# A change to a kernel

A Trainium2 kernel in Tile. Each change is traced through the code before it is run; then its result is given, and at the end why.

## The inputs

From the reference program:

~~~python
D_MODEL = 1024
BATCH = 1
SEQ = 1024
DEPTH = 2
DEC_BATCH = 8
DEC_SEQ = 8
PAST_LEN = 8192
PAGE_SIZE = 128
N_MIXERS = 2
N_CONV_LAYERS = (DEPTH + 1) // 2
N_RWKV_LAYERS = DEPTH // 2
CONV_WIDTH = 31
CONV_STATE = CONV_WIDTH - 1
RWKV_HEAD = 64
RWKV_HEADS = D_MODEL // RWKV_HEAD
DECAY_LORA = 64
AAA_LORA = 64
MV_LORA = 32
GATE_LORA = 160
LNX_EPS = 64e-5
MEM_LEN = 256
XA_HEADS = 4
XA_HEAD_DIM = D_MODEL // XA_HEADS
D_FF = 4 * D_MODEL
RMS_EPS = 1e-6
LN_EPS = 1e-5
L2_EPS = 1e-12
kernel_name = 'hybrid_conformer_rwkv7_memxattn_step'
_first_inputs = setup_inputs
_narrow_inputs = setup_inputs
~~~

The reference program's inputs, by name, type and shape:

~~~text
x_prompt: float32 [1, 1024, 1024]
x_sample: float32 [8, 8, 1024]
mem_prompt: float32 [1, 256, 1024]
cache_mem_k: float32 [2, 8, 256, 4, 256]
cache_mem_v: float32 [2, 8, 256, 4, 256]
state_conv: float32 [1, 8, 30, 1024]
state_shift: float32 [1, 8, 1024]
state_wkv: float32 [1, 8, 16, 64, 64]
norm_g: float32 [2, 3, 1024]
final_g: float32 [1024]
cv_w_in: float32 [1, 1024, 2048]
cv_b_in: float32 [1, 2048]
cv_w_dw: float32 [1, 31, 1024]
cv_b_dw: float32 [1, 1024]
cv_ln_g: float32 [1, 1024]
cv_ln_b: float32 [1, 1024]
cv_w_out: float32 [1, 1024, 1024]
cv_b_out: float32 [1, 1024]
rw_mix: float32 [1, 6, 1024]
rw_w_r: float32 [1, 1024, 1024]
rw_w_k: float32 [1, 1024, 1024]
rw_w_v: float32 [1, 1024, 1024]
rw_w_o: float32 [1, 1024, 1024]
rw_w0: float32 [1, 1024]
rw_w1: float32 [1, 1024, 64]
rw_w2: float32 [1, 64, 1024]
rw_a0: float32 [1, 1024]
rw_a1: float32 [1, 1024, 64]
rw_a2: float32 [1, 64, 1024]
rw_v0: float32 [0, 1024]
rw_v1: float32 [0, 1024, 32]
rw_v2: float32 [0, 32, 1024]
rw_g1: float32 [1, 1024, 160]
rw_g2: float32 [1, 160, 1024]
rw_k_k: float32 [1, 1024]
rw_k_a: float32 [1, 1024]
rw_r_k: float32 [1, 16, 64]
rw_lnx_g: float32 [1, 1024]
rw_lnx_b: float32 [1, 1024]
xa_w_q: float32 [2, 1024, 1024]
xa_w_kv: float32 [2, 1024, 2048]
xa_w_o: float32 [2, 1024, 1024]
mlp_w_up: float32 [2, 1024, 4096]
mlp_w_down: float32 [2, 4096, 1024]
~~~

## The kernel

This version passes the check below. Parts that the changes do not touch are left out, as marked.

~~~python
import math
from contextlib import ExitStack
import concourse.bass as bass
import concourse.tile as tile
from concourse import mybir
F32 = mybir.dt.float32
I32 = mybir.dt.int32
F32R = mybir.dt.float32r
AF = mybir.ActivationFunctionType
ALU = mybir.AluOpType
AX = mybir.AxisListType
PSUM = bass.MemoryType.PSUM
DRAM = bass.MemoryType.DRAM
ADD, SUB, MUL, MAX = ALU.add, ALU.subtract, ALU.mult, ALU.max
P = 128
D = 1024
NC8 = D // P
SEQ = 1024
NSEQ = 8
DSEQ = 8
NT = SEQ + NSEQ * DSEQ
PARTS = [(0, 512, [(0, 256), (256, 256)]), (512, 576, [(0, 288), (288, 288)])]
# ... lines 23 to 28 left out
L2_MIN = 1e-24
DECAY = math.exp(-0.5)
GUESS, STEPS = float(0x5F376908), (1.5008789, 1.5000006)
VEC = {}
# ... lines 33 to 36 left out
    VEC[_n] = (_off, _w)
    _off += _w
NVEC = _off
CON = {}
# ... lines 41 to 44 left out
    CON[_n] = (_off, _w)
# ... lines 46 to 52 left out
class Stream:
# ... lines 54 to 60 left out
    def pool(self, ctx, name, bufs=1, **k):
        return ctx.enter_context(self.tc.tile_pool(name=self.name + name, bufs=bufs, reuse_waits="tile", side=self.side, **k))
# ... lines 63 to 66 left out
        self.bufs = TMP.get(self.name + name, TMP[self.name])
        self.ps = self.pool(ctx, "ps" + name, space=PSUM)
    def bank(self, tag="d"):
        if tag not in self.banks:
            tag = "d"
        return self.ps.tile([P, 512], F32, tag=tag, name=self.name + "_" + tag, bufs=self.banks[tag])
# ... lines 73 to 77 left out
    def put(self):
        if self.due:
            dst, wt = self.due
            self.nc.sync.dma_start(out=dst, in_=wt[:, 1].bitcast(F32))
            self.due = None
    def load(self, src, cols=1024, rows=P, lo=None, slot=None, share=None):
        self.put()
        if slot is None:
            slot = self.ring[self.turn % len(self.ring)]
            self.turn += 1
        if lo == "whole":
            pool, tag, n = slot
            wt = pool.tile([P, 2, 1024], F32, tag=tag, name="wf", bufs=n)
            self.nc.sync.dma_start(out=wt[:rows, 0, :cols], in_=src)
            return wt
        pool, tag, n = self.raw
        raw = pool.tile([P, 1024], F32, tag=tag, name="raw", bufs=n)
        self.nc.sync.dma_start(out=raw[:rows, :cols], in_=src)
        pool, tag, n = slot
        wt = pool.tile([P, 2, 1024], F32R, tag=tag, name="wt", bufs=n)
        if share is not None and self.part:
            self.nc.scalar.copy(wt[:, 0], raw)
            self.nc.sync.dma_start(out=wt[:, 1].bitcast(F32), in_=share)
            return wt
        self.loads += 1
        if self.every and self.loads % self.every == 0:
            lo = self.nc.gpsimd
        self.split(wt[:rows, 0, :cols], wt[:rows, 1, :cols], raw[:rows, :cols], lo)
        if share is not None:
            self.due = share, wt
        return wt
    def weights(self, srcs):
        return Weights(self, srcs)
    def prod(self, out, terms):
        last = len(terms) - 1
        for i, (wh, wl, mh, ml) in enumerate(terms):
            self.nc.tensor.matmul(out, lhsT=wh, rhs=mh, start=(i == 0), stop=False)
            self.nc.tensor.matmul(out, lhsT=wh, rhs=ml, start=False, stop=False)
            self.nc.tensor.matmul(out, lhsT=wl, rhs=mh, start=False, stop=(i == last))
class Weights:
    def __init__(self, stream, srcs):
        self.stream, self.srcs, self.tiles = stream, list(srcs), []
        self.more(1)
    def more(self, used):
        while self.srcs and len(self.tiles) + used < self.stream.deep:
            self.tiles.append(self.stream.load(*self.srcs.pop(0)))
    def take(self, k):
        while len(self.tiles) < k:
            self.tiles.append(self.stream.load(*self.srcs.pop(0)))
        t, self.tiles = self.tiles[:k], self.tiles[k:]
# ... lines 128 to 131 left out
def body(tc, nc, es, a, o):
    def pool(ctx, name, bufs=1, **k):
        return ctx.enter_context(tc.tile_pool(name=name, bufs=bufs, reuse_waits="tile", **k))
    const = pool(es, "const")
    dram = es.enter_context(tc.tile_pool(name="dram", bufs=1, space=DRAM))
    vec = const.tile([P, NVEC], F32, name="vec")
    nc.sync.dma_start(out=vec, in_=a["vec"])
    def col(name, c):
        off = VEC[name][0] + c
        return vec[:, off:off + 1]
    def con_tile(pool, name):
        off, w = CON[name]
        t = pool.tile([P, w], F32, name="c_" + name, tag="c_" + name)
        nc.sync.dma_start(out=t, in_=a["con"][:, off:off + w])
        return t
    ident = con_tile(const, "ident")
    means = con_tile(const, "means")
    epsv = const.tile([P, 1], F32, name="epsv")
    nc.vector.memset(epsv, LNX_EPS)
    last = const.tile([P, NC8], F32, name="last")
    hist = const.tile([P, NC8, HIST], F32, name="hist")
# ... lines 153 to 158 stand in the diff
    RAW = (rawp, "raw", RAWS)
    xt = [None, None]
    def use_part(ctx, s, name):
        n = PARTS[s.part][1]
        s.use_ring([(s.pool(ctx, "ring" + name), "w", RING.get(s.name + name, 2))])
        hp = s.pool(ctx, "part" + name)
        s.x1 = hp.tile([P, NC8, 1 + n], F32, name="x" + s.name + name)
        s.x = xt[s.part] = s.x1[:, :, 1:]
        s.hp = hp
    def pair(s):
        return [s.hp.tile([P, NC8, PARTS[s.part][1]], F32R, tag=t, name=t + s.name) for t in ("hA", "hB")]
    def load_x(part, src, tiles=None):
        for t0, n in tiles or PARTS[part][2]:
            nc.sync.dma_start(out=xt[part][:, :, t0:t0 + n], in_=src[:, :, t0:t0 + n])
    def rsqrt(pool, v):
        y, t = (pool.tile([P, v.shape[1]], F32, tag=n, name=n, bufs=2) for n in ("ny", "nt"))
        nc.vector.tensor_scalar(out=y.bitcast(I32), in0=v.bitcast(I32), scalar1=-0.5, scalar2=GUESS, op0=MUL, op1=ADD)
        for c in STEPS:
            nc.vector.scalar_tensor_tensor(out=t, in0=y, scalar=-0.5, in1=v, op0=MUL, op1=MUL)
            nc.vector.tensor_mul(t, t, y)
            nc.vector.scalar_tensor_tensor(out=v if c == STEPS[-1] else y, in0=t, scalar=c, in1=y, op0=ADD, op1=MUL)
    def groups(n):
        return [(g, slice(g * P, min(n, g * P + P)), min(n - g * P, P)) for g in range(-(-n // P))]
    def rstd(s, sums, n, eps):
        ps = s.bank("nm")
        v = s.tmp.tile([P, 3], F32, tag="nv", name="nv", bufs=2)
        if n % P:
            nc.gpsimd.memset(v[:, n // P:], 1.0)
        for g, ts, m in groups(n):
            srcs = sums(ts)
            for i, src in enumerate(srcs):
# ... lines 190 to 192 left out
        for g, ts, m in groups(n):
            nc.tensor.matmul(ps[:, P + g * P:P + g * P + m], lhsT=v[:m, g:g + 1].broadcast_to([m, P]), rhs=ident[:m, :m],
# ... lines 195 to 200 left out
    def norm_steps(s, x, gname, g0, emit, tiles):
        for t0, n in tiles:
            acc = s.small("acc")
            for c in range(NC8):
                sq = acc if c == 0 else s.small("sq")
                nc.scalar.activation(sq[:, :n], x[:, c, t0:t0 + n], AF.Square)
                if c:
                    nc.vector.tensor_add(acc[:, :n], acc[:, :n], sq[:, :n])
            yield 3
            rs = rstd(s, lambda ts: [acc[:, ts]], n, RMS_EPS)
            yield 2
            for c in range(NC8):
                emit(c, t0, n, x[:, c, t0:t0 + n], col(gname, g0 + c), rs[:, :n])
# ... lines 214 to 220 left out
    def wide(wt, h, tt, K=8):
        t0, n = tt
        return [(wt[:, 0, k * P:k * P + P], wt[:, 1, k * P:k * P + P], h[0][:, k, t0:t0 + n], h[1][:, k, t0:t0 + n])
                for k in range(K)]
    def gemm(s, weights, h, tiles, evac, last=0):
        for m0, k in [(m, 1) for m in range(NC8 - last)] + [(NC8 - last, last)] * (last > 0):
            wts = weights.take(k)
            for t0, n in tiles:
                for m, wt in enumerate(wts, m0):
                    ps = s.bank()
# ... lines 231 to 238 left out
    def memory(s, h, l):
# ... lines 240 to 248 left out
        for e in range(8):
# ... lines 250 to 252 left out
            sb = s.small("ev")
# ... lines 254 to 257 left out
        for eh in range(2):
            ps = [s.bank() for _ in range(2)]
            for kp in range(4):
                wt, = weights.take(1)
                for mt in range(2):
                    for k in (2 * kp, 2 * kp + 1):
                        lh, ll = (t[:, k, mt * P:mt * P + P] for t in (mh, ml))
# ... lines 265 to 269 left out
            for mt in range(2):
                for h2 in range(2):
                    sb = s.small("ev")
                    nc.scalar.copy(sb[:, :256], ps[mt][:, h2 * 256:h2 * 256 + 256])
                    e0 = eh * 512 + h2 * 256
                    nc.sync.dma_start(out=o["mem_v"][l, mt, :, e0:e0 + 256], in_=sb[:, :256])
                    nc.sync.dma_start(out=kvs[l, 2 * eh + h2, :, 512 + mt * 256:768 + mt * 256], in_=sb[:, :256])
    def convolve(s, cq, part):
        p0, np_, tiles = PARTS[part]
# ... lines 279 to 388 left out
    def conv_out(s, part, h):
        _, np_, tiles = PARTS[part]
        weights = s.weights([(a["cv_w_out"][m], 1024, P) for m in range(8)])
        z = xt[part]
        for t0, n in tiles:
# ... lines 394 to 400 left out
            for c in range(NC8):
                zc = z[:, c, t0:t0 + n]
                nc.vector.tensor_sub(zc, zc, mean[:, :n])
                sq = acc if c == 0 else s.small("sq")
# ... lines 405 to 423 left out
    def attention(s, ap, l, part, h, deep, kv_slot, nmask=1):
        _, np_, tiles = PARTS[part]
# ... lines 426 to 431 left out
        for t0, n in tiles:
# ... lines 433 to 479 left out
        if samples is not None:
            sq = ap.tile([P, NC8, 2, 64], F32R, tag="sq2", name="sq2")
# ... lines 482 to 540 left out
        def s_out(b):
# ... lines 542 to 544 left out
            for hp in range(2):
                vt, = caches.take(1)
                for h2 in range(2):
                    for j in range(2):
                        c0 = j * 512 + h2 * 256
# ... lines 550 to 552 left out
        def s_done():
# ... lines 554 to 558 left out
            for c in range(NC8):
                nc.tensor.transpose(pt[:, c], so[:, c * P:c * P + P], ident[:64, :64])
            s.split(oA[:, :, samples:samples + 64], oB[:, :, samples:samples + 64], pt)
        todo = []
        if samples is not None:
# ... lines 564 to 566 left out
        for hd in range(4):
            kv = s.load(kvs[l, hd], slot=kv_slot)
            for t0 in blocks:
                yield from unit(hd, t0, kv)
                for _ in range(min(per, len(todo))):
# ... lines 572 to 574 left out
        if samples is not None:
# ... lines 576 to 578 left out
    def mlp(s, l, part, h, u):
        x, (_, np_, tiles) = xt[part], PARTS[part]
# ... lines 581 to 584 left out
        for b in range(8):
            for m in range(4):
                wt, = weights.take(1)
                for t0, n in tiles:
                    ps = s.bank()
# ... lines 590 to 597 left out
            for q0 in range(0, 4, k):
                wts = weights.take(k)
                for t0, n in tiles:
                    for q, wt in enumerate(wts, q0):
                        for m2 in range(2):
                            ps = s.bank()
# ... lines 604 to 609 left out
    def projections(s, ctx, part, h):
        p0, np_, tiles = PARTS[part]
        x = xt[part]
        nc.sync.dma_start(out=xs[part], in_=x)
        keep = s.x1
# ... lines 615 to 620 left out
        hp = s.pool(ctx, "pj")
        ks = keep[:, :, 513:].rearrange("p c (b s) -> p c b s", b=NSEQ)
        if part == 0:
            nc.gpsimd.memset(keep[:, :, 0:1], 0.0)
            nc.gpsimd.tensor_copy(last, keep[:, :, np_])
        else:
            s0 = hp.tile([P, NC8, NSEQ], F32, name="s0")
            nc.sync.dma_start(out=s0, in_=a["st_shift"])
            sh = hp.tile([P, NC8, 9], F32, name="sh")
            nc.gpsimd.tensor_copy(keep[:, :, 0], last)
            nc.gpsimd.tensor_copy(sh[:, :, 0:1], keep[:, :, 512:513])
            nc.gpsimd.tensor_copy(sh[:, :, 1:], ks[:, :, :, DSEQ - 1])
            nc.sync.dma_start(out=o["shift"], in_=sh)
# ... lines 634 to 642 stand in the diff
        if part:
            before = hp.tile([P, NC8, NSEQ, DSEQ], F32, name="before")
            for c in range(NC8):
                nc.gpsimd.tensor_copy(before[:, c, :, 1:], ks[:, c, :, :DSEQ - 1])
            nc.gpsimd.tensor_copy(before[:, :, :, 0], s0)
        def mixed(t, i, c, t0, n):
            n1 = min(n, 512 - t0)
            k = i * 8 + c
            nc.scalar.activation(t[:, :n], keep[:, c, 1 + t0:1 + t0 + n], AF.Copy, scale=rest[:, k:k + 1])
            nc.vector.scalar_tensor_tensor(out=t[:, :n1], in0=keep[:, c, t0:t0 + n1], scalar=col("mix", k), in1=t[:, :n1],
                                           op0=MUL, op1=ADD)
            if n1 < n:
                nc.vector.scalar_tensor_tensor(out=t[:, n1:n], in0=before[:, c].rearrange("p b s -> p (b s)"),
                                               scalar=col("mix", k), in1=t[:, n1:n], op0=MUL, op1=ADD)
        def mix(i, tt):
            t0, n = tt
# ... lines 659 to 663 left out
        def hidden(i, names, acts):
            c0, w = lora1[names[0]][0], max(P, sum(lora1[n][1] for n in names))
            first = {"h": w - P}
            for t0, n in tiles:
                banks = [s.bank("hd") for _ in names]
                for c in range(NC8):
                    w1 = hp.tile([P, 160], F32, tag="w1", name="w1", bufs=2)
                    nc.sync.dma_start(out=w1[:, :w], in_=a["lora1"][:, c, c0:c0 + w])
                    hc = hp.tile([P, s.width], F32, tag="hc", name="hc", bufs=2)
                    mixed(hc, i, c, t0, n)
                    for ps, nm in zip(banks, names):
                        m = first.get(nm, 0)
                        nc.tensor.matmul(ps[:, :n], lhsT=w1[:, m:m + P], rhs=hc[:, :n], start=(c == 0),
                                         stop=(c == NC8 - 1))
                    if c < NC8 - 1:
                        yield cost(n, len(names))
                for ps, nm, act in zip(banks, names, acts):
                    k = lora1[nm][1]
                    ts = slice(t0, t0 + n)
                    t = s.small("ev")
                    rows = slice(P - k, P) if nm in first else slice(0, k)
                    nc.scalar.activation(t[:k, :n], ps[rows, :n], act)
                    if k < P:
                        s.split(hid[nm][:k, ts], hid[nm][k:2 * k, ts], t[:k, :n])
                        if k == 32:
                            nc.scalar.copy(hid[nm][2 * k:3 * k, ts], t[:k, :n])
                    else:
                        s.split(lg[:, 0, ts], lg[:, 1, ts], t[:, :n])
# ... lines 692 to 698 stand in the diff
                nc.sync.dma_start(out=raw[q * k:q * k + k, :P], in_=lora2[name][:, m * P:m * P + P])
            nc.scalar.copy(w2[:n * k, 0], raw[:n * k, :P])
            if k == 32:
                lo = w2[64:96, 0]
                nc.vector.tensor_tensor(lo, raw[64:96, :P], lo.bitcast(F32), SUB)
# ... lines 704 to 710 stand in the diff
        def lora(names, slot):
            for m in range(NC8):
                todo = [t for n in names for t in second(n, m)]
                for t0, n in tiles:
                    ps = s.bank()
                    for q, (wt, mv) in enumerate(todo):
                        nc.tensor.matmul(ps[:, :n], lhsT=wt, rhs=mv[:, t0:t0 + n], start=(q == 0),
                                         stop=(q == len(todo) - 1))
                    t = s.small("st")
# ... lines 720 to 728 stand in the diff
                for tt in tiles:
                    t0, n = tt
                    for m, wt in enumerate(wts, m0):
                        ps = s.bank()
# ... lines 733 to 751 stand in the diff
        weights = s.weights([(a["rw_w"][3, m], 1024, P) for m in range(8)])
        for t0, n in tiles:
            for c in range(NC8):
                t = hp.tile([P, 288], F32, tag="yl", name="yl", bufs=2)
                nc.sync.dma_start(out=t[:, :n], in_=yg[part][:, c, t0:t0 + n])
                s.split(h[0][:, c, t0:t0 + n], h[1][:, c, t0:t0 + n], t[:, :n])
                yield .5
        yield from gemm(s, weights, h, tiles, adder(part), 2)
    def final(s, part):
        p0, _, tiles = PARTS[part]
# ... lines 762 to 766 left out
    def pace(first, second):
        gens, clock, waits, done = [first, second], [0.0, 0.0], [None, None], set()
        while gens[0] or gens[1]:
            ready = [i for i in range(2) if gens[i] and (waits[i] is None or waits[i] in done)]
# ... lines 771 to 774 left out
            c = next(gens[i], "end")
# ... lines 776 to 785 left out
    def ahead(gen, by):
        while True:
            with tc.high_priority(by):
                c = next(gen, "end")
# ... lines 790 to 795 left out
    def scaled(gen, by):
        for c in gen:
            yield c if isinstance(c, str) else by * (1.0 if c is None else c)
# ... lines 799 to 801 left out
    sA.part, sB.part = 0, 1
# ... lines 803 to 814 left out
    def att_layer(s, l, **k):
        with ExitStack() as ph:
            s.phase(ph, f"a{l}", **(dict(d=2, sa=2) if s.part else dict(d=4)))
            ap = s.pool(ph, f"at{l}")
            yield from attention(s, ap, l, s.part, pair(s), 1, (ap, "kv", 1))
    def mlp_layer(s, l):
        with ExitStack() as ph:
            s.phase(ph, f"m{l}", d=4 if s.part or l == 0 else 4)
            u = s.pool(ph, f"u{l}").tile([P, 2, 4, PARTS[s.part][1]], F32R, name="u")
# ... lines 824 to 828 left out
    def rwkv_in(s):
        with ExitStack() as ph:
            yield from projections(s, ph, s.part, pair(s))
    def rwkv_scan(s, chunks):
        with ExitStack() as ph:
            run = scan(tc, nc, a, o, s, ph, state, env)
            yield from scaled(ahead(run(chunks), SCAN_AHEAD), SCAN_COST[s.part])
    def rwkv_out(s):
# ... lines 837 to 843 stand in the diff
            use_part(ph, s, "0")
            load_x(0, a["x"][:, :, :512])
            yield from prior(conv_layer(s), "convA")
            yield "memory"
            yield from prior(att_layer(s, 0), "att0A")
            yield "att0!"
            yield from prior(mlp_layer(s, 0), "mlp0A")
            yield "mlp0!"
# ... lines 852 to 894 left out
AHEAD = dict()
# ... lines 896 to 903 left out
ON_ACT = ()
RING = dict()
MEM_START = 0.0
NORM_AHEAD = 0
WHOLE = (True, True)
MEM_COST = 3.0
MEM1 = True
SCAN_AHEAD = 1000
# ... lines 912 to 922 stand in the diff
    cn = s.pool(ph, "scon")
    wk = s.pool(ph, "swk")
    def bank(tag):
        return sps.tile([P, 512], F32, tag=tag, name="p_" + tag, bufs=2 if tag == "pp" else 1)
    shared, turns = bank("half"), [0]
    def half():
        turns[0] += 1
        return shared[:, turns[0] % 2 * 256:turns[0] % 2 * 256 + 256]
    bones = con_tile(cn, "bones")
    masks = {n: con_tile(cn, n) for n in ("strict_p", "incl_p", "pair16", "sel", "sel32") +
             (("strict_s", "incl_s", "rowseq") if s.part else ())}
    sel = masks["sel"]
    def filled(shape, name, value):
        t = cn.tile(shape, F32, name=name)
        nc.gpsimd.memset(t, value)
# ... lines 938 to 1021 stand in the diff
        Aq = new([P, 8, 2, 64], "Aq")
        ms, mi = (masks[n + kind].unsqueeze(1).broadcast_to([P, 4, 64]) for n in ("strict", "incl"))
        for q in range(2):
            cs = slice(4 * q, 4 * q + 4)
            pas = [bank("pp").rearrange("p (c w) -> p c w", c=4) for _ in heads]
            for i in range(4):
                for (h, hs), pa in zip(heads, pas):
                    nc.tensor.matmul(pa[:, i], lhsT=bk[hs, 4 * q + i].rearrange("p j t -> p (j t)"),
                                     rhs=ar[hs, 4 * q + i].rearrange("p j t -> p (j t)"), start=True, stop=True)
            for (h, hs), pa in zip(heads, pas):
                nc.scalar.copy(at[hs, cs], pa[:64, :, :64])
                nc.vector.tensor_tensor(Aak[64:, cs, h], pa[64:, :, :64], ms[64:], MUL)
                nc.vector.tensor_tensor(Aq[:, cs, h], pa[:, :, 64:], mi, MUL)
                yield
        UV = new([P, 8, 2, 64], "UV")
        pv = bank("pp")
        for q in range(4):
            nc.tensor.transpose(pv[:, q * P:q * P + P], v[:, q * P:q * P + P], ident)
        for i in range(2):
            nc.scalar.copy(UV[64:, i::2].rearrange("p c h t -> p c (h t)"),
                           pv[64 * i:64 * i + 64].rearrange("p (c w) -> p c w", c=4))
        yield
        BK = new([P, 8, 2, 64], "BK")
        for q in range(2):
            pb = bank("pp")
            for i in range(4):
                nc.tensor.transpose(pb[:, i * P:i * P + P], bk[:, 4 * q + i].rearrange("p j t -> p (j t)"), ident)
            nc.scalar.copy(BK[:, 4 * q:4 * q + 4].rearrange("p c h t -> p (c h t)"), pb)
            yield
        pav = bank("pp")
        for c in range(8):
            for h, hs in heads:
                nc.tensor.matmul(pav[hs, c * 64:c * 64 + 64], lhsT=Aak[64:, c, h], rhs=UV[64:, c, h], start=True, stop=True)
# ... lines 1055 to 1065 stand in the diff
        return x.rearrange("p k (i j) -> p k i j", j=16)[:, :, :, :b]
    def invert(at, tt, deep):
        nc.scalar.copy(dg[:, :8], at[:, :, :32])
        for q in (1, 3):
            nc.scalar.copy(dg[quads[q], :8], at[quads[q], :, 32:])
        dt = new([P, 32], "dt")
        nc.vector.transpose(dt, d32)
        nc.vector.reciprocal(dt, dt)
        d = new([P, 16], "d16")
        nc.vector.tensor_scalar(out=d, in0=dt[:, :16], scalar1=sel[:, 0:1], scalar2=None, op0=MUL)
        nc.vector.scalar_tensor_tensor(out=d, in0=dt[:, 16:], scalar=sel[:, 1:2], in1=d, op0=MUL, op1=ADD)
        W = new([P, 256], "W16").rearrange("p (t s) -> p t s", t=16)
        nc.vector.tensor_tensor(W, masks["pair16"].rearrange("p (t s) -> p t s", t=16),
                                d.unsqueeze(2).broadcast_to([P, 16, 16]), MUL)
        R = new([P, 512], "M16").rearrange("p (t x) -> p t x", t=16)
        nc.vector.transpose(R, dg.rearrange("p i (b t) -> p t (i b)", b=2))
        A = new([P, 272], "A16")
        A3 = A[:, :256].rearrange("p (t s) -> p t s", t=16)
        nc.vector.tensor_scalar(out=A3, in0=R[:, :, :16], scalar1=sel[:, 0:1], scalar2=None, op0=MUL)
        nc.vector.scalar_tensor_tensor(out=A3, in0=R[:, :, 16:], scalar=sel[:, 1:2], in1=A3, op0=MUL, op1=ADD)
        T = new([P, 272], "T16")
        nc.vector.tensor_tensor(T[:, :256], A[:, :256], W.rearrange("p t s -> p (t s)"), MUL)
        T3 = T[:, :256].rearrange("p (t s) -> p t s", t=16)
        nc.vector.tensor_tensor(T3, T3, d.unsqueeze(1).broadcast_to([P, 16, 16]), MUL)
        nc.vector.tensor_copy(T.rearrange("p (t s) -> p t s", t=16)[:, :, 0], d)
        for b in (2, 4, 8) if deep else (2, 4):
            yield
            k = 8 // b
            M = new([P, 512], "M16")[:, :k * b * b * b].rearrange("p (k i c j) -> p k i c j", k=k, i=b, c=b)
            Y = new([P, 64], "Y16")[:, :k * b * b].rearrange("p (k i c) -> p k i c", k=k, i=b)
            for in0, in1, out in ((diag_block(A, b, 1, 0), diag_block(T, b, 0, 0), Y),
                                  (diag_block(T, b, 1, 1), Y, diag_block(T, b, 1, 0))):
                for q in range(k):
                    nc.vector.tensor_tensor(M[:, q], in0[:, q].unsqueeze(2).broadcast_to([P, b, b, b]),
                                            in1[:, q].rearrange("p j c -> p c j").unsqueeze(1).broadcast_to([P, b, b, b]),
                                            MUL)
                nc.vector.tensor_reduce(out=out, in_=M, axis=AX.X, op=ADD)
        ts = new([P, 512], "M16").rearrange("p (t j s) -> p t j s", t=16, j=2)
        nc.vector.tensor_tensor(ts, T[:, :256].rearrange("p (t s) -> p t s", t=16).unsqueeze(2).broadcast_to(
            [P, 16, 2, 16]), masks["sel32"].rearrange("p (j s) -> p j s", j=2).unsqueeze(1).broadcast_to(
                [P, 16, 2, 16]), MUL)
        td = new([P, 16, 32], "td")
        nc.vector.transpose(td.rearrange("p i (b t) -> p t (i b)", b=2), ts.rearrange("p t j s -> p t (j s)"))
        td = td[:, :8]
        def iv():
            return half().rearrange("p (i t) -> p i t", i=8)
        if deep:
            T = new([P, 8, 32], "T32")
# ... lines 1114 to 1126 left out
            T = new([P, 8, 32], "T32")
# ... lines 1128 to 1130 left out
            for i in range(8):
                for h in range(2):
                    nc.tensor.matmul(px[quads[2 * h + 1], i], lhsT=at[quads[2 * h], i, 32:], rhs=T[quads[2 * h], i],
                                     start=True, stop=True)
            X = new([P, 256], "W16").rearrange("p (i t) -> p i t", i=8)
# ... lines 1136 to 1151 left out
    def solve(w, pz, cs, n):
        UV = w["UV"]
        Z = new([P, n, 64], f"Z{n}")
        nc.vector.tensor_add(Z, pz[:, :, :64], w["AV"][:, cs])
# ... lines 1156 to 1158 left out
                nc.tensor.matmul(pz[s, g, 64:128], lhsT=w["tt"][s, c], rhs=Z[s, g], start=True, stop=True)
# ... lines 1160 to 1162 left out
    def step(w, y, S):
        UV = w["UV"]
# ... lines 1165 to 1167 left out
                nc.tensor.matmul(pz[s, i], lhsT=w["ar"][s, i, 0], rhs=S[s, i], start=True, stop=True)
        Z = new([P, 8, 64], "Z8")
        nc.vector.tensor_add(Z, pz, w["AV"])
        yield
        pu = v3(bank("pz"))
        for i in range(8):
            for h, s in heads:
                nc.tensor.matmul(pu[s, i], lhsT=w["tt"][s, i], rhs=Z[s, i], start=True, stop=True)
        nc.vector.tensor_copy(UV[:64, :, 0], pu[:64])
        nc.scalar.copy(UV[:64, :, 1], pu[64:])
        for q in range(2):
            py = half()
            for i in range(4):
                for h, s in heads:
                    nc.tensor.matmul(py[s, i * 64:i * 64 + 64], lhsT=S[s, 4 * q + i], rhs=w["ar"][s, 4 * q + i, 1],
                                     start=(i == 0), stop=False)
            for i in range(4):
                for h, s in heads:
                    nc.tensor.matmul(py[s, i * 64:i * 64 + 64], lhsT=UV[:, 4 * q + i, h], rhs=w["Aq"][:, 4 * q + i, h],
                                     start=False, stop=(i == 3))
            nc.scalar.copy(y[:, 256 * q:256 * q + 256], py)
        pz = v3(bank("pz"))
        for i in range(8):
            for h, s in heads:
                nc.tensor.matmul(pz[s, i], lhsT=w["BK"][:, i, h], rhs=UV[:, i, h], start=True, stop=True)
        nc.vector.tensor_add(S, pz, S)
        nc.vector.tensor_tensor(S, S, w["pcs"].unsqueeze(2).broadcast_to([P, 8, 64]), MUL)
    def step_samples(w, y, q):
        UV, cs = w["UV"], slice(4 * q, 4 * q + 4)
        S0 = []
        for c in range(8)[cs]:
            t = v3(w512())
            nc.sync.dma_start(out=t, in_=a["st_wkv"][:, c])
            S0.append(t)
        py = bank("pp").rearrange("p (c i t) -> p c i t", c=4, i=2)
        for g, c in enumerate(range(8)[cs]):
            for b in range(NSEQ):
                ts = slice(DSEQ * b, DSEQ * b + DSEQ)
                for h, s in heads:
                    nc.tensor.matmul(py[s, g, :, ts], lhsT=S0[g][s, b], rhs=w["ar"][s, c, :, ts], start=True, stop=True)
        zt = new([P, 256], "W16").rearrange("p (c t) -> p c t", c=4)
# ... lines 1209 to 1211 left out
        pz = bank("pz").rearrange("p (g x) -> p g x", g=4)
        for g in range(4):
            for h, s in heads:
                nc.tensor.matmul(pz[s, g, :64], lhsT=zt[s, g], rhs=ident[s, s], start=True, stop=True)
        yield from solve(w, pz, cs, 4)
        for g, c in enumerate(range(8)[cs]):
            ps = bank("pp")
            for h, s in heads:
                um = v3(w512())
                nc.vector.tensor_tensor(um, UV[:, c, h:h + 1].broadcast_to([P, NSEQ, 64]),
                                        masks["rowseq"].unsqueeze(2).broadcast_to([P, NSEQ, 64]), MUL)
                nc.tensor.matmul(ps[s], lhsT=w["BK"][:, c, h], rhs=flat(um), start=True, stop=True)
            S1 = S0[g]
            nc.vector.tensor_add(flat(S1), flat(S1), ps)
            nc.gpsimd.tensor_tensor(S1, S1, w["pcs"][:, c].unsqueeze(2).broadcast_to([P, NSEQ, 64]), MUL)
            nc.sync.dma_start(out=o["wkv_s"][c], in_=S1)
            yield
        pu = bank("pp")
        for g, c in enumerate(range(8)[cs]):
            for h, s in heads:
                nc.tensor.matmul(pu[s, g * 64:g * 64 + 64], lhsT=UV[:, c, h], rhs=w["Aq"][:, c, h], start=True, stop=True)
        nc.vector.tensor_add(y[:, 256 * q:256 * q + 256], y[:, 256 * q:256 * q + 256], pu[:, :256])
    def finish(w, y):
        chunk = w["chunk"]
        py = bank("pz")
        nc.tensor.matmul(py, lhsT=bones, rhs=y, start=True, stop=True)
        nc.vector.scalar_tensor_tensor(out=y, in0=py, scalar=-1.0 / 64, in1=y, op0=MUL, op1=ADD)
        yield
        rs = w512("rs")
        nc.scalar.activation(rs, y, AF.Square, scale=1.0 / 8)
        py = bank("pz")
        nc.tensor.matmul(py, lhsT=bones, rhs=rs, start=True, stop=True)
# ... lines 1244 to 1256 stand in the diff
        w["tt"] = tts[n % 2]
        yield from invert(w["at"], w["tt"], w["chunk"] is not None)
        yield
    def rest(w):
        chunk = w["chunk"]
        y = w512("y")
        if chunk is None:
            for i in range(2):
                yield from step_samples(w, y, i)
                yield
        else:
            if chunk == 0:
# ... lines 1269 to 1273 left out
            if chunk == 15:
# ... lines 1275 to 1278 left out
    def together(*gens):
        ret, left = None, list(gens)
        while left:
            for g in list(left):
                try:
                    yield next(g)
                except StopIteration as e:
                    left.remove(g)
                    if g is gens[-1]:
                        ret = e.value
        return ret
    def run(chunks):
# ... lines 1291 to 1305 stand in the diff
            if chunk is not None:
                gens.append(prep(chunk))
            w = yield from together(*gens)
            inverted, ready = ready, w if chunk is not None else None
    return run
_OUTS = {
    "y": (P, NC8, NT),
    "mem_k": (2, NC8, P, 256),
# ... lines 1314 to 1320 left out
def _constants():
# ... lines 1322 to 1329 left out
    c = {
        "ident": np.eye(P),
        "ident2": np.concatenate([np.eye(64)] * 2),
        "means": np.full((P, P), 1.0 / D),
        "bones": (r[:, None] // 64) == (r[None] // 64),
# ... lines 1335 to 1338 left out
        "pair16": np.broadcast_to(pair.reshape(1, 256), (P, 256)),
# ... lines 1340 to 1342 left out
        "colseq": np.broadcast_to(((np.arange(8)[:, None]) == (t // 8)[None]).reshape(1, 512), (P, 512)),
        "rst_p": np.broadcast_to((np.arange(512) % 64 != 0)[None], (P, 512)),
        "rst_s": np.broadcast_to((np.arange(512) % 8 != 0)[None], (P, 512)),
    }
    return np.ascontiguousarray(np.concatenate([c[n].astype(np.float32) for n in CON], axis=1))
def _layout(i):
# ... lines 1349 to 1359 left out
    v = {
# ... lines 1361 to 1364 left out
        "mix": vecs(i["rw_mix"]), "w0": vecs(i["rw_w0"]), "a0": vecs(i["rw_a0"]), "k_k": vecs(i["rw_k_k"]),
        "k_a": vecs(i["rw_k_a"]), "r_k": vecs(i["rw_r_k"]), "lnx_g": vecs(i["rw_lnx_g"]), "lnx_b": vecs(i["rw_lnx_b"]),
    }
    kv = i["xa_w_kv"]
    xs = i["x_sample"].reshape(NSEQ * DSEQ, D)
    out = {
        "vec": np.concatenate([v[n] for n in VEC], axis=1),
        "con": _constants(),
# ... lines 1373 to 1394 left out
def _unlayout(r):
# ... lines 1396 to 1400 left out
    ws = r["wkv_s"].reshape(NC8, 2, 64, NSEQ, 64).transpose(3, 0, 1, 4, 2).reshape(NSEQ, 16, 64, 64)
# ... lines 1402 to 1431 left out
~~~

## The check

Each version is built for the chip and then run in the instruction-level simulator with its race detector on. The run must end, and the outputs must be finite and agree with the reference within bounds. A version can fail by a data race, a semaphore race, a deadlock, NaN or inf, wrong values, a read of memory that it has not written, or a refusal by the build. The simulator fills memory that was never written with NaN and refuses most reads of bytes that still belong to an earlier tile. Tile gives a tile its slot at its first write; tiles of one tag take their slots in the order in which the code first writes them, while other ready work may be reordered; a deadlock over slots is found when the kernel is built.

## Change 1, to the kernel above

~~~diff
--- before.py
+++ after.py
@@ -153,6 +153,9 @@
     kvs = dram.tile([2, 4, P, 1024], F32, name="kvs")
     xs = [dram.tile([P, NC8, n], F32, name=f"xs{i}") for i, (_, n, _) in enumerate(PARTS)]
     scr = [[dram.tile([P, 6, n], F32, name=f"scr{i}_{m}") for m in range(NC8)] for i, (_, n, _) in enumerate(PARTS)]
+    tls = [[dram.tile([P, 7, n], F32, name=f"tls{i}_{m}") for m in range(NC8)] for i, (_, n, _) in enumerate(PARTS)]
+    sums = [const.tile([P, NC8, n], F32, name=f"sums{i}") for i, n in enumerate((8, 9))]
+    ends = [const.tile([P, NC8, n], F32, name=f"ends{i}") for i, n in enumerate((8, 16))]
     low = [[dram.tile([P, 1024], F32, name=f"low{i}_{m}") for m in range(NC8)] for i in range(3)]
     yg = [dram.tile([P, NC8, n], F32, name=f"yg{i}") for i, (_, n, _) in enumerate(PARTS)]
     rawp = pool(es, "raw")
@@ -634,9 +637,9 @@
         lora1 = {"w": (0, 64), "a": (64, 64), "g": (128, 128), "h": (256, 32)}
         lora2 = {"w": a["w2"], "a": a["a2"], "g": a["g2"][:128], "h": a["g2"][128:]}
         weights = s.weights([(a["rw_w"][i, m], 1024, P, None, None, low[i][m]) for i in range(3) for m in range(NC8)])
-        one, lh = (hp.tile([P, np_], F32R, name=f"l{n}") for n in "wh")
+        lw, la, lh = (hp.tile([P, np_], F32R, name=f"l{n}") for n in "wah")
         lg = hp.tile([P, 2, np_], F32R, name="lg")
-        hid = {"w": one, "a": one, "h": lh}
+        hid = {"w": lw, "a": la, "h": lh}
         rest = hp.tile([P, 48], F32, name="rest")
         nc.vector.tensor_scalar(out=rest, in0=vec[:, VEC["mix"][0]:VEC["mix"][0] + 48], scalar1=-1.0, scalar2=1.0, op0=MUL,
                                 op1=ADD)
@@ -692,7 +695,7 @@
                 yield cost(n, len(names))
         def second(name, m):
             raw = hp.tile([P, 160], F32, tag="raw1", name="raw2", bufs=2)
-            w2 = hp.tile([P, 2, P], F32R, tag="w2", name="w2", bufs=2)
+            w2 = hp.tile([P, 2, P], F32R, tag="w2", name="w2", bufs=3)
             k = lora1[name][1]
             n = {32: 3, 64: 2, 128: 1}[k]
             for q in range(n):
@@ -704,7 +707,7 @@
                 return [(w2[:96, 0], lh[:96])]
             nc.vector.tensor_tensor(w2[:, 1], raw[:, :P], w2[:, 0].bitcast(F32), SUB)
             if k == 64:
-                return [(w2[:, 0], one), (w2[:, 1], one)]
+                return [(w2[:, 0], hid[name]), (w2[:, 1], hid[name])]
             return [(w2[:, 0], lg[:, 0]), (w2[:, 0], lg[:, 1]), (w2[:, 1], lg[:, 0])]
         def store(t, m, slot, t0, n):
             nc.scalar.dma_start(out=scr[part][m][:, slot, t0:t0 + n], in_=t[:, :n])
@@ -720,9 +723,82 @@
                     if slot == 5:
                         nc.scalar.copy(t[:, :n], ps[:, :n])
                     else:
-                        nc.scalar.activation(t[:, :n], ps[:, :n], AF.Sigmoid, bias=col("w0" if slot == 3 else "a0", m))
+                        nc.scalar.activation(t[:, :n], ps[:, :n], AF.Sigmoid, bias=col("w0" if slot == 0 else "a0", m))
                     store(t, m, slot, t0, n)
                     yield cost(n, len(names))
+        half, pieces = (192, (0, 3, 6)) if part else (256, (0, 4))
+        ld = hp.tile([P, 7, half], F32, name="ld")
+        kk, t1, rst = (hp.tile([P, half], F32, name=n) for n in ("kk", "t1", "rst"))
+        ones = hp.tile([P, half // 64 * 65], F32, name="ones")
+        nc.gpsimd.memset(ones, 1.0)
+        if part:
+            tail = hp.tile([P, NSEQ * 9], F32, name="tail")
+            nc.gpsimd.memset(tail, 1.0)
+        bones = con_tile(hp, "bones")
+        less = hp.tile([P, NC8], F32, name="less")
+        nc.vector.tensor_scalar(out=less, in0=vec[:, VEC["k_a"][0]:VEC["k_a"][0] + 8], scalar1=-1.0, scalar2=None, op0=MUL)
+        off = CON["rst_p"][0]
+        nc.sync.dma_start(out=rst, in_=a["con"][:, off:off + half])
+        if part:
+            off = CON["rst_s"][0]
+            last_rst = hp.tile([P, half], F32, name="last_rst")
+            nc.gpsimd.tensor_copy(last_rst[:, :128], rst[:, :128])
+            nc.sync.dma_start(out=last_rst[:, 128:], in_=a["con"][:, off:off + 64])
+        def runs(t, c0):
+            n = min(8 - c0, half // 64) * 64
+            got = [t[:, :n].rearrange("p (c t) -> p c t", t=64)]
+            return got + [t[:, n:half].rearrange("p (c t) -> p c t", t=DSEQ)] if n < half else got
+        cuts = [ones[:, :half // 64 * 65].rearrange("p (c t) -> p c t", t=65)]
+        if part:
+            cuts += [cuts[0][:, :2], tail[:].rearrange("p (c t) -> p c t", t=9)]
+        def stage(m, c0):
+            nch = half // 64
+            tail_in = c0 + nch > 8
+            e_runs = cuts[1:] if tail_in else cuts[:1]
+            w, r, ag, k, v, g, bo = (ld[:, i] for i in range(7))
+            nc.scalar.activation(kk, k, AF.Copy, scale=col("k_k", m))
+            nc.scalar.activation(t1, k, AF.Square, scale=col("k_k", m))
+            ps = s.bank()
+            for i in range(nch):
+                for hs in (slice(0, 64), slice(64, P)):
+                    nc.tensor.matmul(ps[hs, i:i + 1], lhsT=t1[hs, 64 * i:64 * i + 64], rhs=bones[hs, hs][:, :1],
+                                     start=True, stop=True)
+            nc.vector.tensor_scalar_max(sums[part][:, m, c0:c0 + nch], ps[:, :nch], L2_MIN)
+            nc.vector.tensor_tensor_scan(out=w, data0=last_rst if tail_in else rst, data1=w, initial=0.0, op0=MUL, op1=ADD)
+            for e, l in zip(e_runs, runs(w, c0)):
+                nc.scalar.activation(e[:, :, 1:], l, AF.Exp, scale=-DECAY)
+            nc.scalar.activation(w, w, AF.Exp, scale=DECAY)
+            yield .3
+            nc.scalar.activation(t1, ag, AF.Identity, scale=col("k_a", m), bias=less[:, m:m + 1])
+            nc.vector.scalar_tensor_tensor(out=ag, in0=kk, scalar=-1.0, in1=ag, op0=MUL, op1=MUL)
+            nc.vector.scalar_tensor_tensor(out=t1, in0=t1, scalar=1.0, in1=k, op0=ADD, op1=MUL)
+            nc.vector.scalar_tensor_tensor(out=bo, in0=r, scalar=col("r_k", m), in1=t1, op0=MUL, op1=MUL)
+            nc.gpsimd.tensor_tensor(ag, ag, w, MUL)
+            nc.gpsimd.tensor_tensor(k, t1, w, MUL)
+            for i, (e, l, x1, x2, x3) in enumerate(zip(e_runs, (64, DSEQ), runs(r, c0), runs(kk, c0), runs(w, c0))):
+                e0, e1 = (8, 16) if i else (c0, min(8, c0 + nch))
+                nc.gpsimd.tensor_copy(ends[part][:, m, e0:e1], e[:, :, l])
+                nc.gpsimd.tensor_tensor(x1, x1, e[:, :, 1:], MUL)
+                nc.vector.tensor_tensor(x3, x2, e[:, :, :l], MUL)
+            yield .3
+            ps = s.bank()
+            nc.tensor.matmul(ps[:, :half], lhsT=bones, rhs=bo, start=True, stop=True)
+            nc.vector.tensor_tensor(bo, v, ps[:, :half], MUL)
+            nc.vector.scalar_tensor_tensor(out=bo, in0=bo, scalar=col("lnx_b", m), in1=g, op0=ADD, op1=MUL)
+            nc.scalar.activation(g, g, AF.Copy, scale=col("lnx_g", m))
+            yield .3
+        def staged():
+            old = None
+            for m in range(NC8):
+                yield 0
+                for c0 in pieces:
+                    if old is not None:
+                        nc.sync.dma_start(out=old, in_=ld)
+                    ts = slice(64 * c0, 64 * c0 + half)
+                    nc.sync.dma_start(out=ld[:, :6], in_=scr[part][m][:, :, ts])
+                    yield from stage(m, c0)
+                    old = tls[part][m][:, :, ts]
+            nc.sync.dma_start(out=old, in_=ld)
         def project(slot, after, *sides):
             for m0, k in ((0, 2), (2, 1), (3, 1), (4, 1), (5, 1), (6, 2)):
                 wts = weights.take(k)
@@ -733,19 +809,23 @@
                         s.prod(ps[:, :n], wide(wt, h, tt))
                         t = s.small("st")
                         nc.scalar.copy(t[:, :n], ps[:, :n])
-                        store(t, m, (slot + 1) % 3, t0, n)
+                        store(t, m, (1, 3, 4)[slot], t0, n)
                         yield cost(n)
                         for side in sides:
                             yield next(side, 0)
+                    if slot == 2 and m0:
+                        for _ in range(1 + 3 * len(pieces)):
+                            yield next(tiles_of, 0)
                     if m0 == 6 and after is not None:
                         yield from mix(after, tt)
         for tt in tiles:
             yield from mix(0, tt)
-        yield from project(0, 2, hidden(1, "w", [AF.Tanh]))
-        yield from project(1, 3, hidden(5, "gh", [AF.Sigmoid, AF.Sigmoid]), lora("w", 3))
-        yield from project(2, None, hidden(4, "a", [AF.Copy]), lora("gh", 5))
+        tiles_of = staged()
+        yield from project(0, 2, hidden(1, "w", [AF.Tanh]), hidden(4, "a", [AF.Copy]))
+        yield from project(1, 3, hidden(5, "gh", [AF.Sigmoid, AF.Sigmoid]), lora("w", 0))
+        yield from project(2, None, lora("a", 2), lora("gh", 5))
         s.put()
-        yield from lora("a", 4)
+        yield from tiles_of
     def mixer_out(s, hp, part, h):
         _, np_, tiles = PARTS[part]
         load_x(part, xs[part])
@@ -837,7 +917,7 @@
         with ExitStack() as ph:
             s.phase(ph, "wo", d=4)
             yield from mixer_out(s, s.pool(ph, "yl"), s.part, pair(s))
-    env = dict(con_tile=con_tile, col=col, vec=vec, yg=yg, ident=ident, epsv=epsv, scr=scr)
+    env = dict(con_tile=con_tile, col=col, vec=vec, yg=yg, ident=ident, epsv=epsv, tls=tls, sums=sums, ends=ends)
     def first():
         s = sA
         with ExitStack() as ph:
@@ -912,11 +992,11 @@
 CONV_COST = 0.96
 TMP = dict(A=dict(acc=2, sq=2, rs=2, h=2, sg=2, ev=2, dl=2, st=2), B=dict(h=2, sg=2, ev=2, sq=2), Bp=dict(dl=2, st=2), Bm0=dict(sg=2))
 PE_PAIRS = (4, 3)
-BUF = dict(w=5, bon=2, at=2, ar=2, Aq=2, UV=2, AV=2, BK=2, v=2, pcs=3)
+BUF = dict(w=5, ld=3, at=2, Aq=2, UV=2, AV=2, BK=2, v=2, pcs=3)
 def scan(tc, nc, a, o, s, ph, kept, env):
     state, states = kept
     con_tile, col, vec = (env[n] for n in ("con_tile", "col", "vec"))
-    yg, ident, epsv, scr = (env[n] for n in ("yg", "ident", "epsv", "scr"))
+    yg, ident, epsv, tls, sums, ends = (env[n] for n in ("yg", "ident", "epsv", "tls", "sums", "ends"))
     heads = [(h, slice(64 * h, 64 * h + 64)) for h in range(2)]
     quads = [slice(32 * q, 32 * q + 32) for q in range(4)]
     sps = s.pool(ph, "ps_scan", space=PSUM)
@@ -938,84 +1018,33 @@
         return t
     tts = [filled([P, 8, 64], f"tt{i}", 0.0) for i in range(2)]
     Y32 = filled([P, 8, 32], "Y32", 0.0)
-    E65 = filled([P, 8, 65], "E65", 1.0)
     dg = filled([P, 16, 32], "dgz", 0.0)
     d32 = filled([P, 32], "d32", 1.0)
     def new(shape, tag, bufs=1):
         return wk.tile(shape, F32, tag=tag, name=tag, bufs=(BUF if s.part else {**BUF, "w": 4}).get(tag, bufs))
-    def load_con(name, tag):
-        off, w = CON[name]
-        masks[name[:3]] = t = new([P, w], tag)
-        nc.sync.dma_start(out=t, in_=a["con"][:, off:off + w])
     def w512(tag="w"):
         return new([P, 512], tag)
     def v3(t):
         return t.rearrange("p (c t) -> p c t", c=8)
     def flat(t):
         return t.rearrange("p c t -> p (c t)")
-    def bvec(name):
-        off, _ = VEC[name]
-        return vec[:, off:off + 8].unsqueeze(2).broadcast_to([P, 8, 64])
     def load(dst, c, slots):
         part, t0 = (1, 512) if c is None else (c // 8, c % 8 * 64)
         for m in range(NC8):
-            nc.sync.dma_start(out=dst[..., m * 64:m * 64 + 64], in_=scr[part][m][:, slots, t0:t0 + 64])
+            nc.sync.dma_start(out=dst[:, m], in_=tls[part][m][:, slots, t0:t0 + 64])
     def prep(chunk):
         sam = chunk is None
         kind = "_s" if sam else "_p"
-        ld = new([P, 4, 512], "ld")
-        load(ld, chunk, slice(1, 5))
-        r, k, ws, ag = (ld[:, i] for i in range(4))
+        part, n = (1, 8) if sam else (chunk // 8, chunk % 8)
+        ld = new([P, 8, 4, 64], "ld")
+        load(ld, chunk, slice(0, 4))
+        ar, bk = ld[:, :, :2], ld[:, :, 2:]
         v = w512("v")
-        load(v, chunk, 0)
-        ar = new([P, 8, 2, 64], "ar")
-        bk = new([P, 8, 2, 64], "bk")
-        kk = w512()
-        nc.vector.tensor_tensor(v3(kk), v3(k), bvec("k_k"), MUL)
-        sq = w512()
-        nc.scalar.activation(sq, kk, AF.Square)
-        L = ws
-        nc.vector.tensor_tensor_scan(out=L, data0=masks["rst"], data1=ws, initial=0.0, op0=MUL, op1=ADD)
-        if sam:
-            E = w512()
-            nc.scalar.activation(E, L, AF.Exp, scale=-DECAY)
-        else:
-            E = E65
-            nc.scalar.activation(E[:, :, 1:], v3(L), AF.Exp, scale=-DECAY)
-        En = L
-        nc.scalar.activation(En, L, AF.Exp, scale=DECAY)
-        if sam:
-            pcs = new([P, 8, 8], "pcss")
-            nc.gpsimd.tensor_copy(pcs, E.rearrange("p (c b s) -> p c b s", c=8, b=8)[:, :, :, 7])
-            e4, k4 = (t.rearrange("p (c b s) -> p c b s", c=8, b=8) for t in (E, kk))
-            a4 = ar[:, :, 0].rearrange("p c (b s) -> p c b s", b=8)
-            nc.vector.tensor_tensor(a4[:, :, :, 1:], k4[:, :, :, 1:], e4[:, :, :, :7], MUL)
-            nc.vector.tensor_copy(a4[:, :, :, 0], k4[:, :, :, 0])
-        else:
-            pcs = new([P, 8], "pcs")
-            nc.gpsimd.tensor_copy(pcs, E[:, :, 64])
-            nc.gpsimd.tensor_tensor(ar[:, :, 0], v3(kk), E[:, :, :64], MUL)
-        t1 = w512()
-        nc.vector.scalar_tensor_tensor(out=v3(t1), in0=v3(ag), scalar=-1.0, in1=bvec("k_a"), op0=ADD, op1=MUL)
-        bp = ag
-        nc.vector.scalar_tensor_tensor(out=bp, in0=kk, scalar=-1.0, in1=ag, op0=MUL, op1=MUL)
-        nc.gpsimd.tensor_tensor(bk[:, :, 0], v3(bp), v3(En), MUL)
-        km = t1
-        nc.vector.scalar_tensor_tensor(out=km, in0=t1, scalar=1.0, in1=k, op0=ADD, op1=MUL)
-        nc.gpsimd.tensor_tensor(ar[:, :, 1], v3(r), v3(E) if sam else E[:, :, 1:], MUL)
-        nc.gpsimd.tensor_tensor(bk[:, :, 1], v3(km), v3(En), MUL)
-        rk = w512()
-        t = w512()
-        nc.gpsimd.tensor_tensor(v3(t), v3(r), bvec("r_k"), MUL)
-        nc.vector.tensor_tensor(rk, t, km, MUL)
+        load(v3(v), chunk, 4)
+        pcs = ends[part][:, :, 8:] if sam else ends[part][:, :, n]
         yield
-        ss = bank("pp")
-        for q in range(4):
-            nc.tensor.matmul(ss[:, 2 * q:2 * q + 2], lhsT=sq[:, q * P:q * P + P], rhs=bones[:, ::64], start=True, stop=True)
-        d4 = d32[:, :16].rearrange("p (q c i) -> p q c i", c=2, i=2)
-        for cp, ps in heads:
-            for h, hs in heads:
-                nc.vector.tensor_scalar_max(d4[hs, :, cp], ss[ps, h:8:2].unsqueeze(2).broadcast_to([64, 4, 2]), L2_MIN)
+        d4 = d32[:, :16].rearrange("p (c i) -> p c i", i=2)
+        nc.vector.tensor_copy(d4, sums[part][:, :, n].unsqueeze(2).broadcast_to([P, 8, 2]))
         yield
         at = new([P, 8, 64], "at")
         Aak = new([P, 8, 2, 64], "Aak")
@@ -1055,11 +1084,7 @@
         AV = new([P, 8, 64], "AV")
         nc.scalar.copy(flat(AV), pav)
         yield
-        sb = bank("pp")
-        nc.tensor.matmul(sb, lhsT=bones, rhs=rk, start=True, stop=True)
-        bon = w512("bon")
-        nc.vector.tensor_tensor(bon, v, sb, MUL)
-        return dict(chunk=chunk, ar=ar, at=at, Aq=Aq, UV=UV, AV=AV, BK=BK, bon=bon, pcs=pcs)
+        return dict(chunk=chunk, ar=ar, at=at, Aq=Aq, UV=UV, AV=AV, BK=BK, pcs=pcs)
     def diag_block(t, b, r, c):
         off = (r * 16 + c) * b
         x = t.rearrange("p (k x) -> p k x", k=8 // b)[:, :, off:off + 16 * b]
@@ -1244,13 +1269,11 @@
         yield
         nc.scalar.activation(rs, py, AF.Ln, bias=epsv)
         nc.scalar.activation(rs, rs, AF.Exp, scale=-0.5)
-        gg = w512("gg")
-        load(gg, chunk, 5)
+        gb = new([P, 8, 2, 64], "gb")
+        load(gb, chunk, slice(5, 7))
         nc.gpsimd.tensor_mul(y, y, rs)
-        nc.gpsimd.tensor_tensor(v3(y), v3(y), bvec("lnx_g"), MUL)
-        nc.gpsimd.tensor_tensor(v3(y), v3(y), bvec("lnx_b"), ADD)
-        nc.gpsimd.tensor_add(y, y, w["bon"])
-        nc.gpsimd.tensor_mul(y, y, gg)
+        nc.gpsimd.tensor_mul(v3(y), v3(y), gb[:, :, 0])
+        nc.gpsimd.tensor_add(v3(y), v3(y), gb[:, :, 1])
         part, t0 = (1, 512) if chunk is None else (chunk // 8, chunk % 8 * 64)
         nc.sync.dma_start(out=yg[part][:, :, t0:t0 + 64], in_=v3(y))
     def inverse(n, w):
@@ -1291,15 +1314,11 @@
         chunks = list(chunks)
         n, ready, inverted = 0, None, None
         if chunks[0] is None:
-            load_con("rst_s", "rst")
             w = yield from prep(None)
-            load_con("rst_p", "rst")
             ready = yield from together(inverse(0, w), prep(chunks[1]))
             yield from together(rest(w), inverse(1, ready))
             n, chunks, ready, inverted = 2, chunks[2:], None, ready
             ready = yield from prep(chunks.pop(0))
-        else:
-            load_con("rst_p", "rst")
         for chunk in chunks + [None, None]:
             gens = ([rest(inverted)] if inverted else []) + ([inverse(n, ready)] if ready else [])
             n += bool(ready)
~~~

### Trace

1. The diff, hunk by hunk.
 - DRAM `tls` (7 slots per m), SBUF `sums` (8 or 9 columns) and `ends` (8 or 16 columns) are added.
 - In `projections`, the shared tile `one` becomes `lw` and `la`.
 - `second`: tag "w2" goes from 2 to 3 slots; the 64-row case reads `hid[name]`.
 - `lora`: the w0 bias is chosen by slot 0. New tiles `ld`, `kk`, `t1`, `rst`, `ones`, `tail`, `last_rst`, `less`, `bones`; new generators `stage` and `staged`.
 - `project`: stores go to slots (1, 3, 4), and `tiles_of` is advanced inside the tile loop for slot 2. The side generators are rearranged.
 - `env`, `BUF` and `scan`: `prep` loads slots 0..3 as ar/bk and slot 4 as v. `pcs` and the norm sums come from SBUF. `finish` loads slots 5..6 as `gb`. The rst loads go.

2. Slot numbering of `scr`. `store(t, m, (1, 3, 4)[slot], ...)` gives r=1, k=3, v=4. `lora("w", 0)`, `lora("a", 2)` and `lora("gh", 5)` fill 0, 2 and 5. `stage` unpacks `w, r, ag, k, v, g, bo`, so indices 0..5 agree and 6 is computed. The bias test `slot == 0` matches w. The numbering holds.

3. Does `hidden(4, "a")` beside `hidden(1, "w")` need more banks than exist? Each holds one "hd" bank over its eight matmuls, two in all. `hidden(5, "gh")` already takes two at once with `[s.bank("hd") for _ in names]`. Each hidden yields 8 times per tile, 16 in all, and `project` calls each side 8 x 2 = 16 times, so each one's last split is issued inside project 0. Outputs go to `lw` and `la` separately. Closed.

4. "w2" slots in project 2. `lora("a", 2)` keeps one w2 over two tiles, while `lora("gh", 5)` keeps two: three live. Order of first writes is a0, g0, h0, a1; a1 waits for a0, whose last matmul stands earlier in the trace. Three slots suffice.

5. Scan algebra. `x3` = kk*E shifted lands in slot 0, r*E in slot 1, -kk*a*En in slot 2, km*En in slot 3. `ar = ld[:, :, :2]` and `bk = ld[:, :, 2:]` take those pairs. `finish` needs (y*lnx_g + lnx_b + bon)*g; `g*lnx_g` sits in slot 5 and `(v*sum + lnx_b)*g` in slot 6, so y*gb0 + gb1 is the same. For `sums`, the matmul gives 64 time rows on partitions `hs` for each head, and the old `d4` had head on the partition half and chunk in the free dimension: same layout. PSUM is read only by VectorE and ScalarE in the new lines; the GpSimd operands, `ag, w, k, t1, e, x1` among them, are SBUF, so the Trainium skill's rule in "PSUM — Partial Sum Buffer" that GpSimd cannot touch PSUM is kept.

6. Indices in the part-1 tail: half=192, c0=6, nch=3, tail_in true. `sums[..., 6:9]` fits 9 columns. `runs` gives n=128, thus [P,2,64] and [P,8,8]; `cuts[1:]` are [P,2,65] and [P,8,9]. `ends` columns 6:8 and 8:16 fit 16. `last_rst` is written in 0..127 and 128..191. In bounds.

7. Who writes the columns that `staged` reads? `nc.sync.dma_start(out=ld[:, :6], in_=scr[part][m][:, :, ts])` reads all six slots. Slots 0, 1 and 3 are finished in projects 0 and 1. Slots 4, 2 and 5 are written in project 2, by `store(...)` for v and by the two sides, once per (m, tile).

8. How far does one call group advance `staged`? Per m it yields once (`yield 0`) and then three times per piece. `range(1 + 3 * len(pieces))` is 7 for part 0 (pieces 0, 4) and 10 for part 1 (pieces 0, 3, 6). One group is therefore exactly one m. The leftover after the last yield only sets `old` and enters the next m.

9. How often does the group run? `if slot == 2 and m0:` has the same indent as `if m0 == 6 and after is not None: yield from mix(after, tt)`, which uses `tt`, so both are inside `for tt in tiles`. Each part has two tiles. Groups by hand for part 0:
 - m0=2, tile 0: stages m=0; tile 1: m=1. v, a and g of m 0 and 1 were complete at m0=0 (k=2).
 - m0=3, tile 0: m=2, complete. Tile 1: m=3, whose two tiles have just been stored.
 - m0=4, tile 0: m=4. Only columns 0:256 of slots 4, 2 and 5 are stored.
 - m0=4, tile 1: m=5. Nothing of v, a or g for m=5 is stored.
 - m0=5: m=6 and m=7, the same.

10. Is the m=4 group really reading past its writer? Its second piece is c0=4, ts = 256:512, and the read covers slots 0..5. The v copy for (m=4, tile 256) comes in the next trip of `for tt in tiles`, after this group. The sides have also made only nine calls each in project 2: m=0 and 1 used four, m=2 and 3 four, m=4 tile 0 one. So `scr[0][4]` slots 2, 4 and 5 at 256:512 have no earlier writer. Could another line fill them? `scr` is written only by `store`, and each (part, m) has its own DRAM tile. Tile tracks dependencies in the order in which the code issues instructions, so the later stores become writes-after-read and follow the load. No schedule repairs it.

11. Does `pace` or `ahead` change this? `pace` chooses which generator advances next and `ahead` advances its one generator under `tc.high_priority`; inside `projections` the order is fixed by the nested yields. Part 1 repeats the pattern: at m0=4 tile 0, columns 288:576 of m=4 are unwritten while pieces 192:384 and 384:576 are read.

12. The build has no evident objection: these DRAM tiles already have written slots 0, 1 and 3. The SBUF total cannot be formed from the printed lines.

13. Weighing. The m=4 load reads DRAM bytes never written, and m=5, 6 and 7 do so for whole slots; certain on every schedule. Those bytes hold NaN, and would spread into `ag`, `v` and `g` and then `tls`, so NaN is the consequence if the read itself is not refused. Numbering, banks, indices and algebra closed. The forecast is a failure by reading memory that was never written, with NaN as the alternative symptom.

Verdict before the run: it reads memory that it has not written, or goes out of bounds (chance of passing: 4 in 100).

### Result

The version produced NaN or inf.

~~~text
NonfiniteError: scr0_4_77 has 98304 nan elements, 50%
~~~

## Trying a fix

Steps 9 and 10 found this. `scr0_4_77` is `scr[0][4]`; 98304 is 128 x 3 x 256, slots 2, 4 and 5 of columns 256:512, half of the six-slot read. A repair must advance `tiles_of` once per `m0`, after both tiles are stored.

~~~diff
--- before.py
+++ after.py
@@ -814,9 +814,9 @@
                         for side in sides:
                             yield next(side, 0)
-                    if slot == 2 and m0:
-                        for _ in range(1 + 3 * len(pieces)):
-                            yield next(tiles_of, 0)
                     if m0 == 6 and after is not None:
                         yield from mix(after, tt)
+                if slot == 2 and m0:
+                    for _ in range(1 + 3 * len(pieces)):
+                        yield next(tiles_of, 0)
         for tt in tiles:
             yield from mix(0, tt)
~~~

The five groups at `m0` 2 to 6 now stage m=0 to 4, each after its v, a and g stores for both tiles. The closing `yield from tiles_of` stages m=5, 6 and 7 once all sixteen calls of each side are made. Tiles, tags and their slots stay the same. The remaining risk is a wrong value or a race in the new staging or scan code that the NaN hid; its algebra and indices agree on recount. Chance of passing: 85 in 100.

The patched version passed the check.

The run confirms that the moved group closes the NaN and that no second fault shows; it was not run on a chip. The patch cures the fault. In code order it places the staging of m=5, 6 and 7 behind the whole projection; Tile may still reorder work that is ready. The cause's "must advance `tiles_of` once per `m0`" is too strong: after `m0` 6 every store is made, so further groups there would also be safe.

## Why change 1 failed

The deciding rule is Tile's: dependencies follow the order in which the code issues the instructions. A load traced before its writer is ordered before it, and the later store only waits for that load.

Before the change, the printed lines read `scr` only in the scan's `load`, and `projections` had no such reader between its own stores. A chip, not run, would load whatever the DRAM held, so its results would be harmed too.

The trace in hindsight. The cause was reached: steps 8 to 10 decided it, and step 10 names the slots and columns that the message counts. Step 13 ranked a refused read first and NaN as "the alternative symptom"; the run reported NaN, in the source of the load. Step 5 names one dimension wrongly: the free dimension of the old `d4` is the channel group of 128 that `m` counts, not the chunk. Its conclusion stands, since `sums[part][:, :, n]` also runs over `m` for one chunk. Step 3's view of the banks rests on bank counts that are left out, and step 10's claim that `scr` is written only by `store` holds for the printed lines. The result settles the doubt left open in step 12: the build accepted the kernel. The same early reads in m 5 to 7 and in part 1 are gone in the patched version.

To carry over. When a consumer generator is advanced from inside a producer's loops, count its steps per trip and set, for each trip, the last item consumed against the last one fully stored, including the stores made by sibling generators.
